# A change to a kernel

A Trainium2 kernel in raw Bass. Each change is traced through the code before it is run; then its result is given, and at the end why.

## The inputs

From the reference program:

~~~python
D_MODEL = 2048
BATCH = 1
SEQ = 256
DEPTH = 2
MIX_WIDTH = 2048
CONV_WIDTH = 1024
CONV_KERNEL = 31
MOBA_HEADS = 8
MOBA_HEAD_DIM = 128
MOBA_WIDTH = MOBA_HEADS * MOBA_HEAD_DIM
MOBA_BLOCK = 256
MOBA_TOPK = 3
MOBA_QCHUNK = 32
EVEN_IN = 3 * CONV_WIDTH + 4 * MOBA_WIDTH
DSA_HEADS = 16
DSA_HEAD_DIM = 128
DSA_WIDTH = DSA_HEADS * DSA_HEAD_DIM
Q_LORA = 512
KV_LORA = 256
IDX_HEADS = 16
IDX_DIM = 64
DSA_TOPK_MAX = 256
DSA_QCHUNK = 128
ODD_IN = Q_LORA + KV_LORA + IDX_DIM + IDX_HEADS + DSA_WIDTH
N_EVEN = (DEPTH + 1) // 2
N_ODD = DEPTH // 2
EPS = 1e-6
DEPTH_2 = 1
CHUNK = 64
GDN_HEAD_DIM = 128
GDN_WIDTH = D_MODEL // 2
GDN_HEADS = GDN_WIDTH // GDN_HEAD_DIM
SC_WIDTH = D_MODEL - GDN_WIDTH
GDN_CONV = 4
SC_CONV = 3
FFN_CONV = 3
N_MEM = 256
XATTN_HEADS = 4
XATTN_HEAD_DIM = D_MODEL // XATTN_HEADS
D_FF = ((8 * D_MODEL // 3 + 255) // 256) * 256
N_MIX_IN = 4 * GDN_WIDTH + 2 * GDN_HEADS + 3 * SC_WIDTH
_drawn_inputs = setup_inputs
def setup_inputs(seed=0):
    out = dict(first_inputs(seed))
    for name, value in second_inputs(seed + 1).items():
        if name != "x":
            out[name + "_2"] = value
    return out
def setup_inputs(seed=0):
    import zlib
    import numpy as np
    out = dict(_drawn_inputs(seed))
    spreads = {}
    factors = {'even_norm': 7.387,
     'even_b_glu': 8.0,
     'even_b_dw': 5.939,
     'even_conv_ln_g': 8.0,
     'even_conv_ln_b': 8.0,
     'even_b_pw': 6.928,
     'odd_norm': 4.069,
     'odd_q_norm': 5.566,
     'odd_kv_norm': 8.0,
     'odd_ik_ln_g': 5.506,
     'odd_ik_ln_b': 6.53,
     'mix_norm_2': 3.703,
     'gdn_out_norm_2': 34.821,
     'xattn_norm_2': 8.0,
     'mem_norm_2': 8.0,
     'ffn_norm_2': 21.149,
     'final_norm_2': 7.853}
    for name, (base, spread) in spreads.items():
        noise = np.random.default_rng([zlib.crc32(name.encode()), seed]).standard_normal(out[name].shape)
        drawn = base * np.exp(spread * noise) if base else spread * noise
        out[name] = jnp.asarray(drawn.astype(out[name].dtype))
    for name, factor in factors.items():
        out[name] = (out[name] * factor).astype(out[name].dtype)
    return out
~~~

## The kernel

This version passes the check below. Parts that the changes do not touch are left out, as marked.

~~~python
from contextlib import ExitStack, contextmanager
import numpy as np
import concourse.bass as bass
from concourse import mybir
F32 = mybir.dt.float32
F32R = mybir.dt.float32r
ACT = mybir.ActivationFunctionType
ALU = mybir.AluOpType
AX_X = mybir.AxisListType.X
P = 128
T = 256
TT = T // P
D = 2048
KT = D // P
# ... lines 15 to 23 left out
Q_LORA, KV_LORA = 512, 256
QT, CKT = Q_LORA // P, KV_LORA // P
IDX_HEADS, IDX_DIM = 16, 64
DSA_TOPK = T // 4
GH = 8
CHUNK = 64
# ... lines 30 to 37 left out
WIDE = 4 * P
NORMS = ("even_norm", "odd_norm", "mix_norm", "x_norm", "mem_norm", "ffn_norm")
WHL = 4
RING = 2
LAG = 3
ACC = 2
STG = 4
PAD = 4
class Seg:
    def __init__(self, name, units, kt, staged=False, tm=False, wide=False):
# ... lines 48 to 53 stand in the diff
         Seg("e_agate", 8, 16), Seg("e_pw", 8, 8, True), Seg("e_out", 16, 16, wide=True),
         Seg("o_small", 8, 16), Seg("o_gate0", 8, 16), Seg("o_iq", 8, 4),
         Seg("o_gate1", 8, 16), Seg("o_q", 16, 4), Seg("o_out", 16, 16, wide=True),
         Seg("g_qkv", 24, 16, True), Seg("g_ab", 2, 16), Seg("g_z", 8, 16),
         Seg("g_c", 8, 16), Seg("g_h", 8, 16, True), Seg("g_b", 8, 16, True),
         Seg("g_out", 16, 16, wide=True),
         Seg("x_q", 16, 16), Seg("x_k", 16, 16), Seg("x_v0", 8, 16, tm=True),
         Seg("x_v1", 8, 16, tm=True), Seg("x_out", 16, 16, wide=True)]
    for p, (_, tiles) in enumerate(FFN_PARTS):
        s += [Seg(f"f_up{p}", 2 * tiles, 16, True), Seg(f"f_down{p}", 16, tiles, wide=True)]
    n = c = f = w = paired = 0
# ... lines 65 to 71 stand in the diff
        st += g.units if g.staged else 0
        f += 0 if g.wide else g.units
        w += g.units // 4 if g.wide else 0
    return {g.name: g for g in s}
class Chain:
    def __init__(self, eng, sem):
        self.eng, self.sem, self.n, self.reg = eng, sem, 0, None
    def count(self):
        return self.n if self.reg is None else self.n + self.reg
    def link(self, ins):
        self.n += 1
        ins.then_inc(self.sem, 1)
        self.eng.wait_ge(self.sem, self.count())
    @contextmanager
    def loop(self, first, end, step):
        n0 = self.n
# ... lines 88 to 93 left out
def param_rows(a):
# ... lines 95 to 108 left out
    loads, cols = [], {}
    for t, table in enumerate(tables):
        r = 0
        for name, src in table:
# ... lines 113 to 152 left out
def build(nc, a, out):
    S = segments()
# ... lines 155 to 158 left out
    def place(name, shape, dt=F32, off=None):
        size = int(np.prod(shape[1:])) * 4
        if off is None:
# ... lines 162 to 164 left out
    KB = 1024
    ring = [place(f"ring{i}", [P, KT, 2 * P]) for i in range(RING)]
    w_hi = place("w_hi", [P, WHL, KT, P], F32R)
    w_lo = place("w_lo", [P, WHL, KT, P], F32R)
# ... lines 169 to 174 stand in the diff
    H_OFF = at[0]
    h_cat = place("h_cat", [P, KT, 2, T], F32R)
    h_hi, h_lo = h_cat[:, :, 0, :], h_cat[:, :, 1, :]
# ... lines 178 to 180 left out
    ones = place("ones", [P, P])
    causal = place("causal", [P, TT, T])
    eps = place("eps", [P, 1])
# ... lines 184 to 191 left out
    SCR = at[0]
    at[0] += 8 * KB + 256
    AR = at[0]
# ... lines 195 to 212 left out
    ckv = place("ckv", [P, CKT, T], off=AR + 32 * KB)
    ckt = place("ckt", [P, TT, KV_LORA], off=AR + 34 * KB)
    cq = place("cq", [P, QT, T], off=AR + 36 * KB)
    dbias = place("dbias", [P, TT, T], off=AR + 36 * KB)
    ik = place("ik", [P, T], off=AR + 40 * KB)
    iw = psq
    ikt = xsq
    osq = place("osq", [P, 6, T], off=SCR)
    orq = place("orq", [P, 2, T], off=SCR + 6 * KB)
# ... lines 222 to 270 left out
    act_cat = place("act_cat", [P, KT, 2, T], F32R, off=AR)
# ... lines 272 to 283 left out
        return p_third[:] if p_slot(a_) == 2 else pe_p[:, p_slot(a_)]
    ps = [nc.alloc_psum_tensor(f"ps{i}", [P, 512], F32) for i in range(8)]
    acc = ps[0:ACC]
# ... lines 287 to 293 stand in the diff
             "cq_sq", "cq_stat", "cq_std", "cq_normed", "ik_sq", "ik_var", "ik_std", "ckv_normed", "lat_turned", "lat_ready",
             "idx_ready", "relu_ready", "idx_added", "top_ready", "ql_ready", "ql_drained", "ol_ready", "ol_drained",
             "qkv_silu", "masks_ready", "state_zero", "gdn_pe", "gdn_act", "gdn_dve", "gdn_loaded",
             "mem_loaded", "ffn_silu", "ffn_prod", "act_ready",
             "act_chain", "dve_chain", "pool_chain"]
    sem = {n: nc.alloc_semaphore(n) for n in names}
    uk_loaded = [nc.alloc_semaphore(f"uk_loaded{i}") for i in range(UKS)]
    loaded = [nc.alloc_semaphore(f"ring_loaded{i}") for i in range(RING)]
    extra = {S["o_small"].c0 + 3: 2, S["g_ab"].c0: 1}
    seg_of_chunk = {g.c0 + j: (g, j) for g in order for j in range(g.chunks)}
    total_chunks = order[-1].c0 + order[-1].chunks
    loads_to, ends = {}, {}
# ... lines 306 to 312 stand in the diff
    SQUARES = {0: 8, 1: 16, 2: 32, 3: 40, 4: 48, 5: 56, 6: 64}
    def width(g, j):
        if isinstance(j, int):
            if g.name == "o_small" and j == 7:
# ... lines 317 to 319 left out
        return P
    def emptied(g, units, add=0):
        return (sem["summed"], g.d0 + units + add) if g.paired else (sem["drained"], g.f0 + units + add)
# ... lines 323 to 329 stand in the diff
                 "e_pw": (a["even_w_pw"][0], 0), "e_out": (a["even_w_out"][0], 0),
                 "o_gate0": (a["odd_w_in"][0], Q_LORA + KV_LORA + IDX_DIM + IDX_HEADS),
                 "o_gate1": (a["odd_w_in"][0], Q_LORA + KV_LORA + IDX_DIM + IDX_HEADS + 8 * P),
                 "o_iq": (a["odd_w_iq"][0], 0), "o_q": (a["odd_w_qb"][0], 0), "o_out": (a["odd_w_out"][0], 0),
# ... lines 334 to 337 left out
        if g.name in start:
            w, col = start[g.name]
            return [(slice(0, cols2), wview(w, g)[:, :, bass.ds(k * cols2 + col, cols2)])]
        if g.name == "o_small":
            v = wview(a["odd_w_in"][0], g)
            if k < 3:
                return [(slice(0, cols2), v[:, :, k * cols2:(k + 1) * cols2])]
            c0 = Q_LORA + KV_LORA
# ... lines 346 to 350 left out
    def wide_src(g, i, b):
# ... lines 352 to 354 left out
        w, col, t0 = where[g.name]
# ... lines 356 to 369 left out
    def _(sp):
        sp.dma_start(x[:, 0, :], a["x"][0, 0:P]).then_inc(sem["x_loaded0"], 16)
        def load(g, i, b, looped):
            c = g.c0 + b if looped else g.c0 + 2 * i + b
            if looped:
                sp.wait_ge(sem["lo_ready"], g.n0 + 4 * i + 2 * b - 2)
            elif c >= RING:
                sp.wait_ge(sem["lo_ready"], ends[c - RING])
            slot = c % RING
            if g.wide:
                to = flat(ring[slot])[:, 0:2 * g.kq * WIDE].rearrange("p (k n) -> p k n", n=WIDE)
                sp.dma_start(to, wide_src(g, i, b)).then_inc(loaded[slot], 16)
                return
            if g.name.startswith("f_up"):
                srcs = [(slice(0, 2 * P), ffn_src(g, i, b))]
# ... lines 385 to 397 stand in the diff
                    for b in range(2):
                        load(g, i, b, True)
        for c in range(4):
            cols = slice(c * WIDE, (c + 1) * WIDE)
            for t, scaler in enumerate(("dve", "act")):
                sp.wait_ge(sem["out_scaled_" + scaler], c + 1)
                sp.dma_start(out[0, t * P:(t + 1) * P, cols], x[:, t, cols]).then_inc(sem["stored"], 16)
        sp.wait_ge(sem["stored"], 8 * 16)
    @block.gpsimd
    def _(pool):
        ch = Chain(pool, sem["pool_chain"])
        pool.memset(ones[:], 1.0)
        pool.memset(eps[:], EPS)
        ch.link(pool.memset(ident[:], 0.0))
        ch.link(pool.affine_select(out=ident[:], in_=ident[:], compare_op=ALU.not_equal, fill=1.0, base=0,
# ... lines 413 to 416 left out
        for h in range(DSA_HEADS):
            if h < UKS:
                if h == 0:
                    pool.wait_ge(sem["acc_ready"], S["o_gate1"].n0 + 8)
# ... lines 421 to 425 left out
        pool.dma_start(gain1[:], a["final_norm"].unsqueeze(0).to_broadcast([P, D])).then_inc(sem["gain1_loaded"], 16)
        pool.wait_ge(sem["ht_ready"], 8 * 3)
        def select(m, cols, pattern, base_, mult, fill=0.0, op=ALU.is_ge):
# ... lines 429 to 448 left out
        pool.memset(ones[0:1, 0:1], 1.0).then_inc(sem["masks_ready"], 1)
        after(pool, "ab_turn")
        pool.wait_ge(sem["acc_ready"], S["g_b"].n0 + 8)
# ... lines 452 to 454 left out
        pool.wait_ge(sem["h_ready"], H_GROUPS["gdn"] + 4)
        pool.dma_start(memin[:], a["mem_2"][0].rearrange("(t p) d -> p t d", p=P)).then_inc(sem["mem_loaded"], 16)
        for p, (_, tiles) in enumerate(FFN_PARTS):
            up = S[f"f_up{p}"]
            if p:
                down = S[f"f_down{p - 1}"]
                pool.wait_ge(sem["acc_ready"], down.n0 + down.units)
            with ch.loop(0, tiles // 2, 1) as i:
# ... lines 463 to 467 left out
                ch.link(pool.tensor_copy(act_hi[:, t, :], fpr[:]))
                pool.tensor_tensor(act_lo[:, t, :], fpr[:], act_hi[:, t, :].bitcast(F32), ALU.subtract)\
# ... lines 470 to 472 left out
        pool.wait_ge(sem["acc_ready"], last.n0 + last.units)
        pool.dma_start(gain_out[:], a["final_norm_2"].unsqueeze(0).to_broadcast([P, D])).then_inc(sem["gain_out_loaded"], 16)
# ... lines 475 to 477 left out
        return ps[2 + 2 * ((g.w0 + c) % 2):4 + 2 * ((g.w0 + c) % 2)]
    TURN_BANKS = [ps[6], ps[7], ps[2], ps[3]]
    PRM_BANK = 4
# ... lines 481 to 487 stand in the diff
            pe.wait_ge(sem["lo_ready"], k0 + (2 - tok if g.tm else 1))
            if i is not None:
                pe.wait_ge(*emptied(g, n - g.n0 - ACC + 1, WHL * i))
            elif g.f0 + j >= ACC:
                before, at = seg_of_narrow[g.f0 + j - ACC]
                pe.wait_ge(*emptied(before, at + 1))
            cat = h_cat if rhs is None else rhs
            o = bank(g, n)
            for k in range(g.kt):
                if tiles_ready is not None and k % 4 == 0:
                    pe.wait_ge(sem["h_ready"], tiles_ready + k // 4 + 1)
                if norm is not None and k % 2 == 0:
                    pe.wait_ge(sem["ht_ready"], 8 * norm + k // 2 + 1)
                first, end = k == 0, k == g.kt - 1
                if g.tm:
                    t, both_, o_ = slice(tok * P, (tok + 1) * P), slice(slot - tok, slot - tok + 2), o[:, 0:T]
                    mm(o_, cat[:, k, 0, t], w_hi[:, both_, k, :], start=first, stop=False)
                    mm(o_, cat[:, k, 1, t], w_hi[:, both_, k, :], start=False, stop=False)
                    ins = mm(o_, cat[:, k, 0, t], w_lo[:, both_, k, :], start=False, stop=end)
                elif g.paired:
                    mm(o[:, 0:2 * T], whi[slot][:, k, :], flat(cat[:, k]), start=first, stop=False)
                    ins = mm(o[:, T:2 * T], wlo[slot][:, k, :], cat[:, k, 0, :], start=False, stop=end)
                else:
                    mm(o[:m, 0:T], whi[slot][:, k, 0:m], cat[:, k, 0, :], start=first, stop=False)
                    mm(o[:m, 0:T], whi[slot][:, k, 0:m], cat[:, k, 1, :], start=False, stop=False)
# ... lines 513 to 524 stand in the diff
                with pe.Fori(1, g.units // 4) as i:
                    for b in range(4):
                        unit(g, None, g.n0 + b, i, rhs)
        def wide_unit(g, j, cat, tiles_ready, act0):
            n, c, q = g.n0 + j, j // 4, j % 4
            slot, group = n % WHL, g.w0 + c
            pe.wait_ge(sem["lo_ready"], n + 1)
            for t in range(TT):
                o, toks = pair(g, c)[t], slice(t * P, (t + 1) * P)
                if q == 0 and group >= 2:
                    pe.wait_ge(sem["emptied"], 2 * (group - 2) + t + 1)
                for kk in range(g.kq):
                    k = q * g.kq + kk
                    if c == 0 and t == 0:
                        if tiles_ready is not None and k % 4 == 0:
                            pe.wait_ge(sem["h_ready"], tiles_ready + k // 4 + 1)
# ... lines 541 to 549 left out
            ins.then_inc(sem["acc_ready"], 1)
# ... lines 551 to 554 left out
        def turn(norm, b):
            c, half = b // 2, b % 2
            n = 8 * norm + b
            pe.wait_ge(sem["scaled_dve"], 4 * norm + c + 1)
            pe.wait_ge(sem["scaled_act"], 4 * norm + c + 1)
            if b >= 4:
                pe.wait_ge(sem["ht_ready"], n - 3)
# ... lines 562 to 597 left out
        def e_heads_beside(u0):
            def also(j):
                u_ = u0 + j
                if u_ == 1:
                    pe.wait_ge(sem["emptied"], 4)
# ... lines 603 to 615 left out
                if u_ == 13:
                    pe.wait_ge(sem["conv_tap"], TAPS * CT)
                    pe.wait_ge(sem["masked"], HEADS)
                    for c in range(CT):
                        ins = mm(ps[2][:, 0:T], ones[:], conv[:, c, :], start=(c == 0), stop=(c == CT - 1))
                    ins.then_inc(sem["conv_mean"], 1)
            return also
        seg("e_bgate", also=e_heads_beside(0))
        seg("e_agate", also=e_heads_beside(8))
        pe.wait_ge(sem["conv_sq"], 1)
        for c in range(CT):
            ins = mm(ps[3][:, 0:T], ones[:], csq[:, c, :], start=(c == 0), stop=(c == CT - 1))
        ins.then_inc(sem["conv_var"], 1)
        pe.wait_ge(sem["h_ready"], H_GROUPS["conv"] + 2)
        seg("e_pw", rhs=h_cat[:, CT:])
# ... lines 631 to 647 stand in the diff
                                        iw[0:IDX_HEADS, kt * P:(kt + 1) * P], ident[0:IDX_HEADS, 0:IDX_HEADS])
                    for ct in range(CKT):
                        ins = nc.tensor.transpose(ps[6][:, kt * KV_LORA + ct * P:kt * KV_LORA + ct * P + P],
                                                  ckv[:, ct, kt * P:(kt + 1) * P], ident[:])
                ins.then_inc(sem["lat_turned"], 1)
        def index_beside(j):
            if j == 0:
                pe.wait_ge(*emptied(S["o_iq"], 8))
                pe.wait_ge(sem["lat_ready"], 1)
            for h in (2 * j, 2 * j + 1):
                if h >= 4:
                    pe.wait_ge(sem["relu_ready"], h - 3)
                r = slice(IDX_DIM * (h % 2), IDX_DIM * (h % 2) + IDX_DIM)
                for qt in range(TT):
                    ins = mm(ps[2 + h % 4][:, qt * T:(qt + 1) * T], iq[r, h // 2, qt * P:(qt + 1) * P], ik[r, :],
                             start=True, stop=True)
# ... lines 664 to 670 stand in the diff
            if s < DSA_HEADS:
                h = s
                pe.wait_ge(uk_loaded[h % UKS], 32 * (h // UKS + 1))
                if h >= 1:
                    pe.wait_ge(sem["ql_drained"], h)
                for ct in range(CKT):
                    ins = mm(ps[6][:, ct * T:(ct + 1) * T], uk[:, h % UKS, ct * P:(ct + 1) * P], qo[:, h, :],
# ... lines 678 to 733 left out
        def ab_turn():
            pe.wait_ge(*emptied(S["g_ab"], 2))
# ... lines 736 to 843 left out
        def gdn_beside(s0):
            def also(j):
# ... lines 846 to 877 left out
        def heads_beside(v0):
            def also(j):
                v = v0 + j
                if v % 2 == 1 and v < 2 * XH:
                    a_ = A_X + v // 2
                    if v == 1:
                        pe.wait_ge(*emptied(S["x_k"], 16))
# ... lines 885 to 891 left out
        def x_product(h, last_seg):
            a_ = A_X + h
            pe.wait_ge(*emptied(last_seg, 8))
# ... lines 895 to 901 left out
        wide_seg("x_out", tiles_ready=H_GROUPS["xattn"])
        turn_first(5)
        for p in range(3):
            seg(f"f_up{p}", norm=5 if p == 0 else None)
            wide_seg(f"f_down{p}", cat=act_cat, act0=BODY0[p])
    @block.scalar
    def _(act):
        af = nc.scalar.activation
        act.dma_start(x[:, 1, :], a["x"][0, P:2 * P]).then_inc(sem["x_loaded1"], 16)
        for t, r, name, src in loads:
            if name in ("ik_g", "ik_b"):
                for half in range(2):
                    act.dma_start(rows[r:r + 1, t, 64 * half:64 * half + 64], src).then_inc(sem["params_loaded"], 16)
            else:
                act.dma_start(rows[r:r + src.shape[0], t, :], src).then_inc(sem["params_loaded"], 16)
# ... lines 917 to 923 stand in the diff
                act.wait_ge(sem["acc_ready"], kn - WHL + 1 + (1 if before.tm and n % 2 == 0 else 0))
            if g.wide:
                size = g.kq * WIDE
# ... lines 927 to 934 stand in the diff
            j, kn = n - g.n0, n if i is None else n + 4 * i
            act.wait_ge(sem["acc_ready"], kn + 1)
            jj = j if i is None else j + 4 * i
            src = bank(g, n)[:, T:2 * T] if g.paired else bank(g, n)[:, 0:T]
            at_j = bass.ds(jj, 1)
            if g.staged:
                s, ks = g.s0 + j, g.s0 + j + (0 if i is None else 4 * i)
                act.wait_ge(sem["posted"], ks - STG + 1)
                ins = af(stage[:, s % STG, PAD:PAD + T], src, ACT.Copy)
            elif g.name == "e_gt":
                ins = af(sig[:, at_j, :].rearrange("p a t -> p (a t)"), src, ACT.Sigmoid, bias=col("b_glu", CT + jj))
            elif g.name in ("e_k", "e_q"):
                ins = af({"e_k": ke, "e_q": qe}[g.name][:, at_j, :].rearrange("p a t -> p (a t)"), src, ACT.Copy)
# ... lines 948 to 980 left out
        def col(name, j=0):
            return prm[:, bass.ds(j + COL[name], 1)]
        def split_to(n1):
            for n in range(st["split"], n1):
                g, j = seg_of_unit[n]
                split(g, j, n)
            st["split"] = max(st["split"], n1)
        def drain_to(n1):
            for n in range(st["drained"], n1):
                drain(seg_of_unit[n][0], n)
            st["drained"] = max(st["drained"], n1)
        def late_silu(i):
            act.wait_ge(sem["posted"], S["g_qkv"].s0 + 4 * i + 4)
            v = qkv[:, bass.ds(4 * i, 4), :].rearrange("p a t -> p (a t)")
# ... lines 995 to 1001 stand in the diff
                if late:
                    late(0, j)
            if not straight and g.units > 4:
                with act.Fori(1, g.units // 4) as i:
                    for b in range(4):
                        split(g, None, g.n0 + b, i)
                        drain(g, g.n0 + b - LAG, i)
                        if late:
                            late(i, b)
                st["split"], st["drained"] = g.n0 + g.units, g.n0 + g.units - LAG
        def section(name, ahead=WHL):
            drain_to(S[name].n0)
            split_to(min(S[name].n0 + ahead, UNITS))
        def group_done(g, c, t):
            if t == 0:
                act.wait_ge(sem["row_ready"], g.w0 + c + 1)
            else:
                act.wait_ge(sem["acc_ready"], g.n0 + 4 * c + 4)
        def v_drain(c):
            g = S["e_v"]
            for t in range(TT):
                group_done(g, c, t)
                af(ve[:, t, c * WIDE:(c + 1) * WIDE], pair(g, c)[t][:], ACT.Copy).then_inc(sem["emptied"], 1)
# ... lines 1025 to 1030 left out
        def squares(g, c):
            for t in range(TT):
                act.wait_ge(sem["emptied"], 2 * (g.w0 + c) + t + 1)
# ... lines 1034 to 1038 left out
        def wide_seg(name, beside):
            g = S[name]
            for j in range(g.units):
                split_to(g.n0 + j + 1)
                drain_to(g.n0 + j + 1 - LAG)
# ... lines 1044 to 1047 left out
        def deviation(count, which=0):
            act.wait_ge(sem["totalled"], count)
            af(root[:, which, :], root[:, which, :], ACT.Sqrt, bias=eps[:], scale=1.0 / D).then_inc(sem["std_ready"], 1)
        def norm(k, source, roots, free):
# ... lines 1052 to 1054 left out
            for c in range(5):
# ... lines 1056 to 1060 left out
                if c >= 1:
# ... lines 1062 to 1065 left out
                    if c == 1 and free is not None:
                        act.wait_ge(sem["acc_ready"], free.n0 + free.units)
                    for b in (2 * c - 2, 2 * c - 1):
                        act.wait_ge(sem["turned"], 8 * k + b + 1)
                        for kk in range(2):
                            ins = af(h_hi[:, 2 * b + kk, :], TURN_BANKS[b % 4][:, kk * T:(kk + 1) * T], ACT.Copy,
                                     scale=col(NORMS[k], 2 * b + kk))
                        ins.then_inc(sem["ht_hi"], 1)
        def h_round(group0, groups, source, ready, tile0=0):
            for q in range(groups):
                ready(q)
                af(h_hi[:, tile0 + 4 * q:tile0 + 4 * q + 4], source(q), ACT.Copy).then_inc(sem["hhi_ready"], 1)
# ... lines 1078 to 1094 left out
        def pt_step(a_, pt, src, used, h):
# ... lines 1096 to 1098 left out
            af(pt[:, a_ % 2].rearrange("p a t -> p (a t)"), src[:], ACT.Copy).then_inc(sem["pt_ready"], 1)
        def e_heads_beside(u0):
            def also(i, b):
# ... lines 1102 to 1107 left out
            return also
# ... lines 1109 to 1113 left out
        section("e_pw")
        act.wait_ge(sem["conv_var"], 1)
        af(rstd[:], ps[3][:, 0:T], ACT.Sqrt, bias=eps[:], scale=1.0 / CW).then_inc(sem["conv_std"], 1)
        act.wait_ge(sem["conv_normed"], 1)
        for c in range(CT):
            af(conv[:, c, :], conv[:, c, :], ACT.Silu, bias=col("cln_b", c), scale=col("cln_g", c)).then_inc(sem["conv_silu"], 1)
        h_round(H_GROUPS["conv"], 2, lambda q: conv[:, 4 * q:4 * q + 4], lambda q: act.wait_ge(sem["conv_silu"], 4 * q + 4), CT)
        def ya_round(q):
# ... lines 1122 to 1128 stand in the diff
        h_round(H_GROUPS["qe"], 2, lambda q: qe[:, 4 * q:4 * q + 4], lambda q: None, CT)
        wide_seg("e_out", lambda c: squares(S["e_out"], c))
        section("o_small", 3)
        table_for_roots()
# ... lines 1133 to 1146 stand in the diff
            if 4 * i + b == 5:
                act.wait_ge(sem["cq_normed"], 1)
                af(cq_hi[:], cq[:], ACT.Copy).then_inc(sem["hhi_ready"], 1)
        def relu_step(h):
# ... lines 1151 to 1154 left out
        def index_beside(i, b):
            if 4 * i + b >= 2:
                for h in range(2):
                    relu_step(2 * (4 * i + b - 2) + h)
# ... lines 1159 to 1167 stand in the diff
        section("o_out")
        for s in range(DSA_HEADS + 4):
            if s < DSA_HEADS:
# ... lines 1171 to 1173 left out
                af(qlat[:, s % 2].rearrange("p a t -> p (a t)"), ps[6][:], ACT.Copy).then_inc(sem["ql_drained"], 1)
# ... lines 1175 to 1178 left out
            if s >= 4:
# ... lines 1180 to 1183 left out
                af(olat[:, h % 2].rearrange("p a t -> p (a t)"), ps[5][:], ACT.Copy).then_inc(sem["ol_drained"], 1)
# ... lines 1185 to 1243 left out
        def o_copy(t, j, hh):
            after(act, "o_state", t, j, hh)
            c0 = t * P + j * CHUNK
# ... lines 1247 to 1254 left out
        def o_root(s):
# ... lines 1256 to 1258 left out
            return af(grt[:, s % 2].rearrange("p a t -> p (a t)"), ps[2 + s % 2][:], ACT.Sqrt, bias=eps[:],
                      scale=1.0 / P)
# ... lines 1261 to 1268 left out
        def gdn_beside(s0):
            def also(i, b):
# ... lines 1271 to 1281 left out
        drain_to(S["g_b"].n0 + 8)
# ... lines 1283 to 1300 left out
        def heads_beside(v0):
            def also(i, b):
# ... lines 1303 to 1312 left out
        act.wait_ge(sem["acc_ready"], S["x_v1"].n0 + 8)
# ... lines 1314 to 1320 left out
        for p in range(3):
            bodies = FFN_PARTS[p][1] // 2
            def gate_silu(i):
# ... lines 1324 to 1327 left out
                af(flat(fsg[:]), flat(cvg[:]), ACT.Silu).then_inc(sem["ffn_silu"], 1)
# ... lines 1329 to 1331 left out
            down = S[f"f_down{p}"]
            seg(f"f_up{p}", behind)
            for j in range(down.units):
                split_to(down.n0 + j + 1)
                drain_to(down.n0 + j + 1 - LAG)
# ... lines 1337 to 1340 left out
            if p < 2:
                section(f"f_up{p + 1}", 3)
# ... lines 1343 to 1346 left out
        for c in range(4):
            act.wait_ge(sem["gained"], 8 + 2 * c + 2)
            v = x[:, 1, c * WIDE:(c + 1) * WIDE]
            af(v, v, ACT.Copy, scale=tok_rstd[:, 1:2]).then_inc(sem["out_scaled_act"], 1)
    @block.vector
    def _(dve):
        ch = Chain(dve, sem["dve_chain"])
        tt, stt = nc.vector.tensor_tensor, nc.vector.scalar_tensor_tensor
        st = {"split": 0, "posted": 0}
        def col(name, j=0):
# ... lines 1357 to 1363 stand in the diff
                u0 = ((n - g.n0) % 2) * size
# ... lines 1365 to 1372 stand in the diff
        def conv_post(src, dst, jj, taps, n_taps, stride):
            return conv_to(src, flat(dst[:, bass.ds(jj, 1), :]), n_taps,
                           lambda tap: prm[:, bass.ds(jj + COL[taps] + tap * stride, 1)])
        def conv_to(src, o, n_taps, weight):
            for tap in range(n_taps):
                win = src[:, PAD - n_taps + 1 + tap:PAD - n_taps + 1 + tap + T]
# ... lines 1379 to 1381 left out
                else:
                    ch.link(ins)
                    ins = stt(o, win, w, o, ALU.mult, ALU.add)
            return ins
        def post(g, n, i=None):
# ... lines 1387 to 1398 left out
            dve.wait_ge(*emptied(g, j + 1, 0 if i is None else 4 * i))
# ... lines 1400 to 1416 left out
            elif g.name == "g_b":
                ins = tt(flat(ysc[:, at_j, :]), flat(ysc[:, at_j, :]), z, ALU.mult)
            elif g.name == "e_pw":
                ins = stt(flat(ya[:, at_j, :]), z, col("b_pw", jj), flat(ag[:, at_j, :]), ALU.add, ALU.mult)
# ... lines 1421 to 1423 left out
        def split_to(n1):
            for n in range(st["split"], n1):
                g, j = seg_of_unit[n]
                split(g, j, n)
            st["split"] = max(st["split"], n1)
        def post_to(n1):
            for n in range(st["posted"], n1):
                post(seg_of_unit[n][0], n)
# ... lines 1432 to 1438 stand in the diff
                if also:
                    also(j // 4, j % 4)
            if not straight and g.units > 4:
                with ch.loop(1, g.units // 4, links) as i:
                    for b in range(4):
                        split(g, None, g.n0 + b, i)
                        post(g, g.n0 + b - LAG, i)
                        if also:
                            also(i, b)
                st["split"], st["posted"] = g.n0 + g.units, g.n0 + g.units - LAG
        def section(name, ahead=WHL):
            post_to(S[name].n0)
            split_to(min(S[name].n0 + ahead, UNITS))
        def add(g, c):
            for t in range(TT):
                if t == 0:
                    dve.wait_ge(sem["row_ready"], g.w0 + c + 1)
                else:
                    dve.wait_ge(sem["acc_ready"], g.n0 + 4 * c + 4)
                v = x[:, t, c * WIDE:(c + 1) * WIDE]
                tt(v, v, pair(g, c)[t][:], ALU.add).then_inc(sem["emptied"], 1)
        def gain(table, c, squared, gained):
            for t in range(TT):
                dve.wait_ge(sem["squared"], squared + t + 1)
                cols = slice(c * WIDE, (c + 1) * WIDE)
                tt(x[:, t, cols], x[:, t, cols], table[:, cols], ALU.mult).then_inc(sem["gained"], 1)
# ... lines 1465 to 1477 left out
        def lo(k, b):
            dve.wait_ge(sem["ht_hi"], 8 * k + b + 1)
# ... lines 1480 to 1482 left out
            ins.then_inc(sem["ht_ready"], 1)
# ... lines 1484 to 1500 left out
        def norm(k, source, roots, params=None):
# ... lines 1502 to 1505 left out
        def h_rest(group0, q, source, tile0=0):
            dve.wait_ge(sem["hhi_ready"], group0 + q + 1)
            t = slice(tile0 + 4 * q, tile0 + 4 * q + 4)
            tt(h_lo[:, t], source, h_hi[:, t].bitcast(F32),
               ALU.subtract).then_inc(sem["h_ready"], 1)
# ... lines 1511 to 1523 left out
        def conv_taps(tile0):
            def also(i, b):
# ... lines 1526 to 1550 left out
        def mask_step(a_, bias, scale):
# ... lines 1552 to 1554 left out
            src = ps[2 + a_ % 2][:]
# ... lines 1556 to 1569 left out
        def e_heads_beside(u0):
            taps = conv_taps(CT - 1)
            def also(i, b):
# ... lines 1573 to 1579 left out
                if 7 <= u_ < 7 + HEADS:
                    h = u_ - 7
                    dve.wait_ge(sem["o_ready"], h + 1)
                    dve.wait_ge(*emptied(S["e_bgate"], h + 1))
                    tt(qe[:, h, :], ps[6 + h % 2][:, 0:T], bg[:, h, :], ALU.mult).then_inc(sem["o_drained"], 1)
            return also
        seg("e_bgate", e_heads_beside(0), unrolled=True)
        seg("e_agate", e_heads_beside(8), unrolled=True)
        dve.wait_ge(sem["conv_mean"], 1)
        ch.link(nc.vector.tensor_scalar(psq[:], ps[2][:, 0:T], 1.0 / CW, None, ALU.mult))
        mean = psq[:].unsqueeze(1).to_broadcast([P, CT, T])
        tt(conv[:], conv[:], mean, ALU.subtract).then_inc(sem["conv_centred"], 1)
        section("e_pw")
        dve.wait_ge(sem["conv_std"], 1)
        ch.link(nc.vector.reciprocal(rstd[:], rstd[:]))
        dve.wait_ge(sem["conv_centred"], 1)
        tt(conv[:], conv[:], rstd[:].unsqueeze(1).to_broadcast([P, CT, T]), ALU.mult).then_inc(sem["conv_normed"], 1)
# ... lines 1597 to 1603 stand in the diff
        wide_seg("e_out", lambda c: add(S["e_out"], c))
        section("o_small", 3)
# ... lines 1606 to 1626 stand in the diff
                ch.link(tt(ik[:], ik[:], rstd[:], ALU.mult))
                ch.link(nc.vector.tensor_scalar(ik[:], ik[:], col("ik_g"), col("ik_b"), ALU.mult, ALU.add))
            if 4 * i + b == 6:
                dve.wait_ge(sem["hhi_ready"], H_GROUPS["cq"] + 1)
                tt(cq_lo[:], cq[:], cq_hi[:].bitcast(F32), ALU.subtract).then_inc(sem["h_ready"], 1)
# ... lines 1632 to 1635 left out
        def index_add(h):
# ... lines 1637 to 1639 left out
            for qt in range(TT):
# ... lines 1641 to 1643 left out
                else:
                    ins = stt(isum[:, qt, :], relu[:, h % 2, qt, :], w, isum[:, qt, :], ALU.mult, ALU.add)
            ins.then_inc(sem["idx_added"], 1)
        def index_beside(i, b):
            if 4 * i + b >= 2:
                for h in range(2):
                    index_add(2 * (4 * i + b - 2) + h)
# ... lines 1651 to 1657 stand in the diff
            index_add(h)
        dve.wait_ge(sem["idx_added"], IDX_HEADS)
        ch.link(tt(iwork[:], isum[:], causal[:], ALU.add))
        def top_k(i, b):
            qt = b % 2
            ch.link(nc.vector.max(top8[:, qt, :], iwork[:, qt, :]))
            ch.link(nc.vector.match_replace(out=iwork[:, qt, :], in_to_replace=top8[:, qt, :],
                                            in_values=iwork[:, qt, :], imm_value=TAKEN))
        seg("o_q", top_k, unrolled=True)
        section("o_out")
        ch.link(nc.vector.tensor_scalar(iwork[:], iwork[:], 0.5 * TAKEN, NEG, ALU.is_gt, ALU.mult))
# ... lines 1669 to 1681 left out
        dve.wait_ge(sem["gain1_loaded"], 16)
# ... lines 1683 to 1801 left out
        def gdn_beside(s0):
            def also(i, b):
# ... lines 1804 to 1816 left out
        dve.wait_ge(sem["ht_ready"], 8 * 3)
# ... lines 1818 to 1838 left out
        def heads_beside(v0):
            def also(i, b):
# ... lines 1841 to 1847 left out
            return also
# ... lines 1849 to 1851 left out
        seg("x_v0", heads_beside(0), unrolled=True)
        seg("x_v1", heads_beside(8), unrolled=True)
        section("x_out")
# ... lines 1855 to 1859 left out
        section("f_up0", 3)
        add(S["x_out"], 3)
        norm(5, x, 7)
# ... lines 1863 to 1869 stand in the diff
                    if c == 0:
                        dve.wait_ge(sem["gain_out_loaded"], 16)
                    gain(gain_out, c, SQUARES[5] + 2 * c, 8)
            wide_seg(down.name, down_step)
            if p < 2:
                section(f"f_up{p + 1}", 3)
# ... lines 1876 to 1904 left out
~~~

## The check

Each version is built for the chip and then run in the instruction-level simulator with its race detector on. The run must end, and the outputs must be finite and agree with the reference within bounds. A version can fail by a data race, a semaphore race, a deadlock, NaN or inf, wrong values, a read of memory that it has not written, or a refusal by the build. The simulator fills memory that was never written with NaN and refuses most reads of bytes that still belong to an earlier tile. The race detector takes semaphore waits and drains, with what follows from them, as order. Queue order serves between TensorE's matmuls and transposes, except in the row-tile case below; on another engine it does not order a compute instruction's write after an earlier compute instruction's read, whatever the distance. It also counts as data races, when nothing orders them, two engines on one PSUM bank and 32-partition quadrant, reads included; two matmuls from different row tiles of one tiling mode into one bank and quadrant; and two Pool instructions in which different Q7 cores both read or both write the same 16 partitions, the cores being counted from each operand's start partition. A wait on an engine's compute instruction covers its earlier compute instructions. Most reads of SBUF or PSUM bytes last written under another tensor's name are refused, padding included.

## Change 1, to the kernel above

~~~diff
--- before.py
+++ after.py
@@ -48,6 +48,7 @@
         self.name, self.units, self.kt, self.staged, self.tm, self.wide = name, units, kt, staged, tm, wide
         self.paired = staged or name in ("e_k", "e_q", "o_iq", "o_q", "g_c", "x_q", "x_k")
         self.kq = kt // 4
+        self.per_chunk = 2 if wide else max(2, 2 * KT // kt)
 def segments():
     s = [Seg("e_gt", 8, 16), Seg("e_val", 8, 16, True), Seg("e_k", 8, 16),
          Seg("e_q", 8, 16), Seg("e_v", 8, 16, wide=True), Seg("e_bgate", 8, 16),
@@ -65,7 +66,7 @@
     st = STG
     for g in s:
         g.n0, g.s0, g.c0, g.d0, g.f0, g.w0 = n, st, c, paired, f, w
-        g.chunks = (g.units + 1) // 2
+        g.chunks = (g.units + g.per_chunk - 1) // g.per_chunk
         n += g.units
         c += g.chunks
         paired += g.units if g.paired else 0
@@ -169,6 +170,9 @@
     whi, wlo = [w_hi[:, i] for i in range(WHL)], [w_lo[:, i] for i in range(WHL)]
     def flat(ap):
         return ap.rearrange("p a t -> p (a t)")
+    def chunk(slot, g):
+        n = g.per_chunk * P
+        return flat(ring[slot])[:, 0:g.kt * n].rearrange("p (k n) -> p k n", n=n)
     def quarter(w, g, k):
         return flat(w)[:, k * WIDE:(k + 1) * WIDE]
     x = place("x", [P, TT, D])
@@ -287,7 +291,7 @@
     names = ["params_loaded", "x_loaded0", "x_loaded1", "consts_ready", "rows_turned", "params_ready",
              "hi_ready", "lo_ready", "acc_ready", "drained", "summed", "posted",
              "row_ready", "emptied", "squared", "gained", "totalled", "std_ready", "rstd_ready", "scaled_dve", "scaled_act", "turned",
-             "ht_hi", "ht_ready", "hhi_ready", "h_ready", "x_normed", "gain1_loaded", "gain_out_loaded",
+             "ht_hi", "ht_ready", "tiles_read", "hhi_ready", "h_ready", "x_normed", "gain1_loaded", "gain_out_loaded",
              "conv_tap", "conv_mean", "conv_centred", "conv_sq", "conv_var", "conv_std", "conv_normed", "conv_silu",
              "scores_ready", "masked", "max_ready", "exp_done", "p_ready", "pt_turned", "pt_ready",
              "o_ready", "o_drained", "out_scaled_dve", "out_scaled_act", "stored",
@@ -306,7 +310,7 @@
     for c in range(total_chunks):
         g, j = seg_of_chunk[c]
         loads_to[c] = loads_to.get(c - RING, 0) + 1 + extra.get(c, 0)
-        ends[c] = g.n0 + min(2 * j + 2, g.units)
+        ends[c] = g.n0 + min(g.per_chunk * (j + 1), g.units)
     seg_of_unit = {g.n0 + j: (g, j) for g in order for j in range(g.units)}
     seg_of_narrow = {g.f0 + j: (g, j) for g in order if not g.wide for j in range(g.units)}
     H_GROUPS = {"conv": 0, "ya": 2, "qe": 4, "cq": 6, "cq_again": 7, "gate": 8, "gdn": 12, "xattn": 16}
@@ -323,7 +327,7 @@
     def wview(w, g, k0=0):
         return w.rearrange("(k p) n -> p k n", p=P)[:, k0:k0 + g.kt, :]
     def chunk_src(g, c, k):
-        cols2 = 2 * P
+        cols2 = g.per_chunk * P
         w1, w2 = a["even_w_in"][0], a["w_mix_in_2"][0]
         start = {"e_gt": (w1, CW), "e_val": (w1, 0), "e_q": (w1, 3 * CW), "e_k": (w1, 4 * CW),
                  "e_v": (w1, 5 * CW), "e_bgate": (w1, 6 * CW), "e_agate": (w1, 2 * CW),
@@ -385,13 +389,13 @@
             else:
                 srcs = chunk_src(g, c, 2 * i + b)
             for cols, src in srcs:
-                sp.dma_start(ring[slot][:, 0:g.kt, cols], src).then_inc(loaded[slot], 16)
+                sp.dma_start(chunk(slot, g)[:, :, cols], src).then_inc(loaded[slot], 16)
         for g in order:
             if g.name in ("o_small", "g_ab"):
                 for k in range(g.chunks):
                     load(g, k // 2, k % 2, False)
                 continue
-            for b in range(2):
+            for b in range(min(2, g.chunks)):
                 load(g, 0, b, False)
             if g.chunks > 2:
                 with sp.Fori(1, g.chunks // 2) as i:
@@ -481,7 +485,7 @@
     @block.tensor
     def _(pe):
         mm = nc.tensor.matmul
-        def unit(g, j, n, i=None, rhs=None, tiles_ready=None, norm=None):
+        def unit(g, j, n, i=None, rhs=None, tiles_ready=None, norm=None, read=None):
             slot, m = n % WHL, width(g, j)
             k0 = n if i is None else n + WHL * i
             tok = (n - g.n0) % TT
@@ -513,12 +517,15 @@
                     ins = mm(o[:m, 0:T], wlo[slot][:, k, 0:m], cat[:, k, 0, :], start=False, stop=end)
                 if norm is not None and k % 2 == 1 and k // 2 + 4 < 8:
                     turn(norm, k // 2 + 4)
+                if read is not None and k == QT - 1:
+                    ins.then_inc(sem[read], 1)
             ins.then_inc(sem["acc_ready"], 1)
-        def seg(name, tiles_ready=None, rhs=None, also=None, norm=None):
+        def seg(name, tiles_ready=None, rhs=None, also=None, norm=None, read=None):
             g = S[name]
             straight = g.units % 4 != 0 or g.name == "o_small" or also
             for j in range(g.units if straight else 4):
-                unit(g, j, g.n0 + j, None, rhs, tiles_ready if j == 0 else None, norm if j == 0 else None)
+                unit(g, j, g.n0 + j, None, rhs, tiles_ready if j == 0 else None, norm if j == 0 else None,
+                     read if j == g.units - 1 else None)
                 if also:
                     also(j)
             if not straight and g.units > 4:
@@ -631,17 +638,18 @@
         wide_seg("e_out", tiles_ready=H_GROUPS["ya"])
         turn_first(1)
         seg("o_small", norm=1)
-        pe.wait_ge(sem["cq_sq"], 1)
-        for t in range(QT):
-            mm(ps[2][:, 0:T], ones[:], osq[:, t, :], start=(t == 0), stop=(t == QT - 1))
-        for t in range(CKT):
-            mm(ps[3][:, 0:T], ones[:], osq[:, QT + t, :], start=(t == 0), stop=(t == CKT - 1))
-        mm(ps[4][:, 0:T], ones[0:IDX_DIM, :], ik[0:IDX_DIM, :], start=True, stop=True).then_inc(sem["cq_stat"], 1)
         def key_beside(j):
-            if j == 1:
+            if j == 0:
+                pe.wait_ge(sem["cq_sq"], 1)
+                for t in range(QT):
+                    mm(ps[2][:, 0:T], ones[:], osq[:, t, :], start=(t == 0), stop=(t == QT - 1))
+                for t in range(CKT):
+                    mm(ps[3][:, 0:T], ones[:], osq[:, QT + t, :], start=(t == 0), stop=(t == CKT - 1))
+                mm(ps[4][:, 0:T], ones[0:IDX_DIM, :], ik[0:IDX_DIM, :], start=True, stop=True).then_inc(sem["cq_stat"], 1)
+            if j == 2:
                 pe.wait_ge(sem["ik_sq"], 1)
                 mm(ps[5][:, 0:T], ones[0:IDX_DIM, :], ikt[0:IDX_DIM, :], start=True, stop=True).then_inc(sem["ik_var"], 1)
-            if j == 3:
+            if j == 4:
                 pe.wait_ge(sem["ckv_normed"], 1)
                 for kt in range(TT):
                     nc.tensor.transpose(ps[7][:, T + kt * IDX_HEADS:T + (kt + 1) * IDX_HEADS],
@@ -664,7 +672,7 @@
                 ins.then_inc(sem["idx_ready"], 1)
         seg("o_gate0", also=key_beside)
         seg("o_iq", H_GROUPS["cq"], rhs=cq_cat)
-        seg("o_gate1", also=index_beside)
+        seg("o_gate1", also=index_beside, read="tiles_read")
         seg("o_q", H_GROUPS["cq_again"], rhs=h_cat)
         pe.wait_ge(*emptied(S["o_q"], 16))
         for s in range(DSA_HEADS + 5):
@@ -917,7 +925,7 @@
         st = {"split": 0, "drained": 0, "squared": 0}
         def split(g, j, n, i=None):
             slot, m, kn = n % WHL, width(g, j), (n if i is None else n + 4 * i)
-            c = g.c0 + (n - g.n0) // 2
+            c = g.c0 + (n - g.n0) // g.per_chunk
             act.wait_ge(loaded[c % RING], 16 * loads_to[c] + (0 if i is None else 16 * i))
             if i is not None or n >= WHL:
                 before = seg_of_unit[n - WHL][0] if i is None else g
@@ -927,8 +935,8 @@
                 u0 = ((n - g.n0) % 2) * size
                 af(flat(whi[slot])[:, 0:size], flat(ring[c % RING])[:, u0:u0 + size], ACT.Copy).then_inc(sem["hi_ready"], 1)
                 return
-            u0 = ((n - g.n0) % 2) * P
-            af(whi[slot][:, 0:g.kt, 0:m], ring[c % RING][:, 0:g.kt, u0:u0 + m], ACT.Copy).then_inc(sem["hi_ready"], 1)
+            u0 = ((n - g.n0) % g.per_chunk) * P
+            af(whi[slot][:, 0:g.kt, 0:m], chunk(c % RING, g)[:, :, u0:u0 + m], ACT.Copy).then_inc(sem["hi_ready"], 1)
         def drain(g, n, i=None):
             if g.wide:
                 return
@@ -995,7 +1003,7 @@
             af(v, v, ACT.Silu).then_inc(sem["qkv_silu"], 1)
         def seg(name, late=None, unrolled=False):
             g = S[name]
-            straight = g.units % 4 != 0 or g.name == "o_small" or unrolled
+            straight = g.units % 4 != 0 or g.name == "o_small" or unrolled or g.per_chunk > 2
             for j in range(g.units if straight else 4):
                 split_to(g.n0 + j + 1)
                 drain_to(g.n0 + j + 1 - LAG)
@@ -1122,7 +1130,8 @@
             h_round(H_GROUPS["ya"] + q, 1, lambda _: ya[:, 4 * q:4 * q + 4],
                     lambda _: act.wait_ge(sem["posted"], S["e_pw"].s0 + 4 * q + 4), 4 * q)
         seg("e_pw", lambda i, b: ya_round(0) if 4 * i + b == 7 else None)
-        section("e_out")
+        split_to(S["e_out"].n0 + 1)
+        drain_to(S["e_out"].n0)
         ya_round(1)
         act.wait_ge(sem["acc_ready"], S["e_pw"].n0 + 8)
         act.wait_ge(sem["o_drained"], HEADS)
@@ -1133,14 +1142,16 @@
         squares(S["e_out"], 3)
         norm(1, x, 2, S["e_out"])
         seg("o_small")
-        section("o_gate0")
+        split_to(S["o_gate0"].n0 + 2)
+        drain_to(S["o_gate0"].n0)
         af(osq[:, 0:QT], cq[:], ACT.Square)
         act.wait_ge(*emptied(S["o_small"], 8))
         af(osq[:, QT:QT + CKT], ckv[:], ACT.Square).then_inc(sem["cq_sq"], 1)
-        act.wait_ge(sem["cq_stat"], 1)
-        af(orq[:, 0, :], ps[2][:, 0:T], ACT.Sqrt, bias=eps[:], scale=1.0 / Q_LORA)
-        af(orq[:, 1, :], ps[3][:, 0:T], ACT.Sqrt, bias=eps[:], scale=1.0 / KV_LORA).then_inc(sem["cq_std"], 1)
         def key_beside(i, b):
+            if 4 * i + b == 2:
+                act.wait_ge(sem["cq_stat"], 1)
+                af(orq[:, 0, :], ps[2][:, 0:T], ACT.Sqrt, bias=eps[:], scale=1.0 / Q_LORA)
+                af(orq[:, 1, :], ps[3][:, 0:T], ACT.Sqrt, bias=eps[:], scale=1.0 / KV_LORA).then_inc(sem["cq_std"], 1)
             if 4 * i + b == 4:
                 act.wait_ge(sem["ik_var"], 1)
                 af(rstd[:], ps[5][:, 0:T], ACT.Sqrt, bias=eps[:], scale=1.0 / IDX_DIM).then_inc(sem["ik_std"], 1)
@@ -1159,9 +1170,10 @@
         seg("o_gate0", key_beside)
         seg("o_iq")
         seg("o_gate1", index_beside)
-        section("o_q")
-        act.wait_ge(sem["acc_ready"], S["o_gate1"].n0 + 8)
+        split_to(S["o_q"].n0 + 3)
+        act.wait_ge(sem["tiles_read"], 1)
         h_round(H_GROUPS["cq_again"], 1, lambda q: cq[:], lambda q: None)
+        drain_to(S["o_q"].n0)
         for h in range(IDX_HEADS - 4, IDX_HEADS):
             relu_step(h)
         seg("o_q")
@@ -1357,7 +1369,7 @@
             return prm[:, bass.ds(j + COL[name], 1)]
         def split(g, j, n, i=None):
             slot, m, kn = n % WHL, width(g, j), (n if i is None else n + 4 * i)
-            c = g.c0 + (n - g.n0) // 2
+            c = g.c0 + (n - g.n0) // g.per_chunk
             dve.wait_ge(sem["hi_ready"], kn + 1)
             if g.wide:
                 size = g.kq * WIDE
@@ -1365,8 +1377,8 @@
                 tt(flat(wlo[slot])[:, 0:size], flat(ring[c % RING])[:, u0:u0 + size],
                    flat(whi[slot])[:, 0:size].bitcast(F32), ALU.subtract).then_inc(sem["lo_ready"], 1)
                 return
-            u0 = ((n - g.n0) % 2) * P
-            tt(wlo[slot][:, 0:g.kt, 0:m], ring[c % RING][:, 0:g.kt, u0:u0 + m],
+            u0 = ((n - g.n0) % g.per_chunk) * P
+            tt(wlo[slot][:, 0:g.kt, 0:m], chunk(c % RING, g)[:, :, u0:u0 + m],
                whi[slot][:, 0:g.kt, 0:m].bitcast(F32), ALU.subtract).then_inc(sem["lo_ready"], 1)
         def z_pad(s):
             return stage[:, s % STG]
@@ -1432,7 +1444,7 @@
             st["posted"] = max(st["posted"], n1)
         def seg(name, also=None, links=0, unrolled=False):
             g = S[name]
-            straight = g.units % 4 != 0 or g.name == "o_small" or unrolled
+            straight = g.units % 4 != 0 or g.name == "o_small" or unrolled or g.per_chunk > 2
             for j in range(g.units if straight else 4):
                 split_to(g.n0 + j + 1)
                 post_to(g.n0 + j + 1 - LAG)
@@ -1597,7 +1609,8 @@
         for q in range(2):
             h_rest(H_GROUPS["conv"], q, conv[:, 4 * q:4 * q + 4], CT)
         seg("e_pw", lambda i, b: h_rest(H_GROUPS["ya"], 0, ya[:, 0:4]) if 4 * i + b == 7 else None)
-        section("e_out")
+        split_to(S["e_out"].n0 + 1)
+        post_to(S["e_out"].n0)
         h_rest(H_GROUPS["ya"], 1, ya[:, 4:8])
         for q in range(2):
             h_rest(H_GROUPS["qe"], q, qe[:, 4 * q:4 * q + 4], CT)
@@ -1606,21 +1619,21 @@
         add(S["e_out"], 3)
         norm(1, x, 2)
         seg("o_small")
-        section("o_gate0")
-        dve.wait_ge(sem["cq_stat"], 1)
-        dve.wait_ge(*emptied(S["o_small"], 8))
-        ch.link(nc.vector.tensor_scalar(ikt[:], ps[4][:, 0:T], 1.0 / IDX_DIM, None, ALU.mult))
-        ch.link(tt(ik[:], ik[:], ikt[:], ALU.subtract))
-        tt(ikt[:], ik[:], ik[:], ALU.mult).then_inc(sem["ik_sq"], 1)
-        dve.wait_ge(sem["cq_std"], 1)
-        ch.link(nc.vector.reciprocal(orq[:], orq[:]))
-        for t in range(CKT):
-            ins = stt(ckv[:, t, :], ckv[:, t, :], col("kv_norm", t), orq[:, 1, :], ALU.mult, ALU.mult)
-        ins.then_inc(sem["ckv_normed"], 1)
-        for t in range(QT):
-            ins = stt(cq[:, t, :], cq[:, t, :], col("q_norm", t), orq[:, 0, :], ALU.mult, ALU.mult)
-        ins.then_inc(sem["cq_normed"], 1)
         def key_beside(i, b):
+            if 4 * i + b == 2:
+                dve.wait_ge(sem["cq_stat"], 1)
+                dve.wait_ge(*emptied(S["o_small"], 8))
+                ch.link(nc.vector.tensor_scalar(ikt[:], ps[4][:, 0:T], 1.0 / IDX_DIM, None, ALU.mult))
+                ch.link(tt(ik[:], ik[:], ikt[:], ALU.subtract))
+                tt(ikt[:], ik[:], ik[:], ALU.mult).then_inc(sem["ik_sq"], 1)
+                dve.wait_ge(sem["cq_std"], 1)
+                ch.link(nc.vector.reciprocal(orq[:], orq[:]))
+                for t in range(CKT):
+                    ins = stt(ckv[:, t, :], ckv[:, t, :], col("kv_norm", t), orq[:, 1, :], ALU.mult, ALU.mult)
+                ins.then_inc(sem["ckv_normed"], 1)
+                for t in range(QT):
+                    ins = stt(cq[:, t, :], cq[:, t, :], col("q_norm", t), orq[:, 0, :], ALU.mult, ALU.mult)
+                ins.then_inc(sem["cq_normed"], 1)
             if 4 * i + b == 5:
                 dve.wait_ge(sem["ik_std"], 1)
                 ch.link(nc.vector.reciprocal(rstd[:], rstd[:]))
@@ -1651,7 +1664,7 @@
         seg("o_gate0", key_beside, unrolled=True)
         seg("o_iq")
         seg("o_gate1", index_beside, unrolled=True)
-        section("o_q")
+        section("o_q", 3)
         dve.wait_ge(sem["hhi_ready"], H_GROUPS["cq_again"] + 1)
         tt(h_lo[:, 0:QT], cq[:], h_hi[:, 0:QT].bitcast(F32), ALU.subtract).then_inc(sem["h_ready"], 1)
         for h in range(IDX_HEADS - 4, IDX_HEADS):
@@ -1863,7 +1876,6 @@
         for p in range(3):
             down = S[f"f_down{p}"]
             seg(f"f_up{p}", links=8)
-            section(down.name)
             def down_step(c):
                 add(down, c)
                 if p == 2:
~~~

### Trace

1. Diff, in order:
   - `per_chunk` and `chunks`: ring chunks become 4 units for kt=8 and 8 units for kt=4.
   - `chunk(slot, g)`: a view of a ring slot.
   - New semaphore `tiles_read`.
   - `ends[c]`, `chunk_src`, `load`: follow `per_chunk`; the first-chunk loop becomes `min(2, g.chunks)`.
   - PE `unit`/`seg`: `read` increments a semaphore at `k == QT - 1`.
   - PE `key_beside`: the statistics move into j==0, later hooks to 2 and 4 (ps[2..5], ps[6..7]).
   - `read="tiles_read"` on o_gate1.
   - ACT and DVE `split`: new chunk index and `u0`; `straight` for `per_chunk > 2`.
   - ACT/DVE section calls around e_out, o_gate0 and o_q are re-cut; the statistics move into `key_beside` at step 2; ACT waits on `tiles_read` before `cq_again`.
   - DVE drops `section(down.name)`.

2. Chunk geometry. kt=16 gives max(2, 2)=2; e_pw (8) gives 4; o_iq and o_q (4) give 8. A slot holds 16*256=4096 elements. `chunk` takes 8*512=4096 or 4*1024=4096, so it fits exactly. Chunks: e_pw 2, o_iq 1, o_q 2. The source column step is `k * cols2` with cols2 512 or 1024, so o_q chunk 1 covers columns 1024..2047. The unit column is `((n - g.n0) % 8) * 128`, at most 896+128=1024. In range.

3. Ring counts. Does the single-chunk o_iq break slot parity? `c` follows `g.c0`, and `loads_to[c]` builds on `c - RING`, so the per-slot cumulative count stays right. Each new-size chunk is one DMA, matching `+1`. `min(2, 1)` keeps o_iq from loading a second chunk. The looped loads (`g.chunks > 2`) only meet 2-unit chunks, where `g.n0 + 4*i + 2*b - 2` ends chunk 2i+b-2. For o_q chunk 0 the wait is `ends[c - RING]`, taken over any segment. ACT and DVE unroll o_q and e_pw, so the constant `loads_to[c]` is right there; PE keeps its loop but touches no chunk. Closed.

4. e_out. ACT `split_to(n0+1)` before `drain_to(n0)`: that split needs `acc_ready` n0-3, e_pw unit 4. e_pw is paired; unit 4 needs unit 2 summed. After its seg ACT has drained units 0..4, and DVE posted 0..4. No new blocking.

5. o_gate0. ACT `split_to(n0+2)`: unit 1 waits `acc_ready` ≥ n0-2, so o_small unit 5, whose bank needs unit 3 emptied; five are drained. Then the drains, `cq_sq`. PE unit 0 needs lo 0 from the DVE seg, then hook 0 waits `cq_sq` and raises `cq_stat`. ACT hook at 2 takes `cq_stat` and raises `cq_std`; DVE hook at 2 has split units 0..2, raises `ik_sq`, takes `cq_std`. PE unit 2 needs unit 0 drained, done by ACT at j=3, whose next blocking hook is 4 (`ik_var`); PE hook 2 raises it. PE hook 4 needs `ckv_normed` from DVE hook 2. No cycle.

6. `tiles_read` placement. o_gate1 is neither paired nor tm, so `ins` at k=3 is the wlo matmul, and the k=15 matmul carries `acc_ready`; they are different instructions. `also` makes PE straight, so `read` reaches unit j=7. QT=512/128=4. The increment after k=3 of the last unit covers all reads of h_cat tiles 0..3; matmuls complete in program order, as the Trainium skill's TensorE page states. ACT then writes `h_hi[:, 0:4]`, and DVE `h_lo[:, 0:QT]` after `hhi_ready`. Units 7's k=4..15 read other tiles. No overlap of bytes.

7. Can that increment be reached? The order on ACT after `seg("o_gate1", index_beside)` is now `split_to(S["o_q"].n0 + 3)`, `act.wait_ge(sem["tiles_read"], 1)`, `h_round`, and only then `drain_to(S["o_q"].n0)`. The old `section` drained first.
   Drain state at the end of the seg: first pass j=0..3 drains up to n0+1, unit 0; the loop trip i=1 drains `g.n0 + b - LAG` plus 4, units 1..4; `st["drained"] = g.n0 + 8 - 3`. So units 0..4 are drained, 5, 6, 7 are not.

8. PE side. Unit 7 runs with i None, so `elif g.f0 + j >= ACC` gives `seg_of_narrow[g.f0 + 5]`, and `emptied(before, 6)` is `drained` ≥ f0+6 (o_gate1 is not paired). This wait stands before the k loop, so before the k=3 matmul. Unit 5's `drained` increment must come from ACT's `drain`.

9. Does ACT drain unit 5 earlier by another route? `split_to(o_q.n0+3)` only splits: units o_q 0, 1, 2 wait `acc_ready` for o_gate1 units 4, 5, 6. Units 5 and 6 need units 3 and 4 drained, which holds, so ACT gets past the splits. `index_beside` runs relu steps 0..11; the increment in `drain` itself lies in omitted lines, but the printed count f0 + units fixes its meaning. PE hooks up to j=6 need `relu_ready` ≤ 10, available. So PE stops at unit 7 with `drained` at f0+5, and ACT stops at `tiles_read` 0. DVE follows in `section("o_q", 3)`: it cannot post the later o_gate1 units, then needs `hhi_ready`. SP and Pool raise neither.

10. Remaining places. DVE without `section(down.name)` leaves the splits to its `wide_seg`; that body is mostly left out, and it lies after the stop. The extra semaphore is one name.

11. Weighing. The ring geometry and the moved statistics close. The wait cycle ACT(`tiles_read`) → PE unit 7(`drained` f0+6) → ACT(`drain_to`) holds on every schedule, since both orders are fixed in queue order. The forecast is a hang in the odd layer, at the end of o_gate1.

Verdict before the run: it deadlocks (chance of passing: 4 in 100).

### Result

The version deadlocked.

~~~text
DeadlockException: Deadlock detected!
simulate(): machine quiescent with 45 timeline(s) still parked — deadlock:
  core 0 I-14127: parked on SemWait { wait: SyncWait { sync_type: semaphore, id: 124, ant_name: Some("tiles_read"), wait_mode: sem_ge_imm, wait_value: Some(1), wait_reg: None }, receive_overhead_ns: 8 }
  core 0 I-17229: parked on SemWait { wait: SyncWait { sync_type: semaphore, id: 125, ant_name: Some("hhi_ready"), wait_mode: sem_ge_imm, wait_value: Some(8), wait_reg: None }, receive_overhead_ns: 7 }
  core 0 I-373: parked on SemWait { wait: SyncWait { sync_type: semaphore, id: 107, ant_name: Some("lo_ready"), wait_mode: sem_ge_imm, wait_value: Some(120), wait_reg: None }, receive_overhead_ns: 0 }
  core 0 I-5435: parked on SemWait { wait: SyncWait { sync_type: semaphore, id: 109, ant_name: Some("drained"), wait_mode: sem_ge_imm, wait_value: Some(86), wait_reg: None }, receive_overhead_ns: 29 }
[cut]
~~~

## Trying a fix

Steps 7 to 9 found it. ACT is parked on `tiles_read` 1, PE on `drained` 86 (f0 80 plus 6) and DVE on `hhi_ready` 8. SP's `lo_ready` 120 is a consequence. The message is cut. ACT must drain `o_gate1` unit 5 before waiting.

~~~diff
--- before.py
+++ after.py
@@ -1172,4 +1172,5 @@
         seg("o_gate1", index_beside)
         split_to(S["o_q"].n0 + 3)
+        drain_to(S["o_gate1"].n0 + 6)
         act.wait_ge(sem["tiles_read"], 1)
         h_round(H_GROUPS["cq_again"], 1, lambda q: cq[:], lambda q: None)
~~~

Unit 5 needs only its own `acc_ready`, which comes before unit 6's, already awaited by the third `o_q` split. Its drain brings `drained` to 86, so PE unit 7 reaches k=3 and raises `tiles_read`. Units 6 and 7 still drain after `h_round`. No count or space changes. The main risk is a fault hidden behind the stop, such as DVE's dropped `section(down.name)`, whose surroundings are partly left out. Chance of passing: 85 in 100.

The patched version passed the check.

The run confirms that no second fault stood behind the stop under this check; the patched version was not run on a chip. The patch cures the fault: unit 5's drain now precedes ACT's wait. It gives up nothing of the change: PE needs that drain before unit 7's k loop starts, so before the matmul at k=3 that signals, and units 6 and 7 still drain after `h_round`. The sentence that unit 5 needs only its own `acc_ready` rested in part on left-out lines of `drain`; the pass shows that no other wait there blocks it. The doubt about the dropped `section(down.name)` did not come true.

## Why change 1 failed

The rule comes from the code: each queue issues its waits in order, so a wait must not stand before the increment that its own producer needs from the same queue. Before the change, `section("o_q")` protected these lines by draining every earlier unit ahead of the wait. These are the program's own semaphore waits, so a chip would hang too (not run); the Trainium skill's page on debugging hangs lists unsatisfiable semaphore waits as a cause.

The trace in hindsight. The forecast was right, and for the real cause; steps 7 and 8 decided it. Step 9 is likely wrong in "it cannot post the later o_gate1 units": DVE is parked on `hhi_ready`, a wait printed after `section("o_q", 3)`, so it seems to have got past those posts. That step leaned on left-out lines of `post`, and the cycle does not depend on it. The `drained` increment itself lies in left-out lines, as step 9 says; the message bears out its reading of the count. Step 10's doubt about `section(down.name)` is not reached in the failing run; the patched version keeps that removal and passed.

To carry over. When a wait is moved ahead of a drain on one engine, count which units that engine has already drained, and check that the producer of the awaited increment does not first wait on one of the drains now behind it.
